# Rebalancing the filler matmuls (`hold`) on the tensor engine across the head, the scan boundary, the row-broadcast stage of the tail, and the expert loop

A Trainium2 kernel in raw Bass, reviewed for correctness before it was run.

## The reference

~~~python
import jax
import jax.numpy as jnp
from jax import lax
import numpy as np
D_MODEL = 1024
BATCH = 1
SEQ = 1024
DEPTH = 1
CTX_LEN = 256
GRID_W = 64
DN_HEADS = 4
DN_DK = 128
DN_DV = 128
SSM_HEADS = 8
SSM_P = 64
SSM_N = 128
SSM_G = 2
CHUNK = 64
CONV_K = 3
N_EXPERTS = 16
EC_CAPACITY_FACTOR = 2
D_EXPERT = 512
EPS = 1e-6
DN_QK = DN_HEADS * DN_DK
DN_VW = DN_HEADS * DN_DV
SSM_DI = SSM_HEADS * SSM_P
SSM_BC = SSM_G * SSM_N
D_MIX = DN_VW + SSM_DI
CONV_SPLITS = (DN_QK, DN_QK, DN_VW, SSM_DI, SSM_BC, SSM_BC)
CONV_CH = sum(CONV_SPLITS)
REST_SPLITS = (DN_VW, SSM_DI, 2 * DN_HEADS, 2 * DN_HEADS, 2 * SSM_HEADS)
D_IN_PROJ = CONV_CH + sum(REST_SPLITS)
kernel_name = "hybrid_dit_deltanet_ssd_ecmoe"
def _split(a, sizes):
    return jnp.split(a, np.cumsum(sizes)[:-1].tolist(), axis=-1)
def _rev(a):
    return a[:, ::-1]
def rms_norm(x, g):
    xf = x.astype(jnp.float32)
    y = xf * lax.rsqrt(jnp.mean(xf * xf, axis=-1, keepdims=True) + EPS)
    return (y * g.astype(jnp.float32)).astype(x.dtype)
def l2_normalize(x):
    xf = x.astype(jnp.float32)
    return xf * lax.rsqrt(jnp.sum(xf * xf, axis=-1, keepdims=True) + EPS)
def modulate(h, shift, scale):
    return h * (1.0 + scale) + shift
def conv_grid(u, w, b):
    bsz, t, ch = u.shape
    rows = t // GRID_W
    img = u.reshape(bsz, rows, GRID_W, ch)
    kern = jnp.transpose(w, (1, 2, 0))[:, :, None, :].astype(u.dtype)
    out = lax.conv_general_dilated(img, kern, window_strides=(1, 1), padding="SAME",
                                   dimension_numbers=("NHWC", "HWIO", "NHWC"),
                                   feature_group_count=ch)
    return out.reshape(bsz, t, ch) + b.astype(u.dtype)
def conv_seq(u, w, b):
    taps = w[:, CONV_K // 2, :].astype(u.dtype)
    t = u.shape[1]
    pad = CONV_K // 2
    up = jnp.pad(u, ((0, 0), (pad, pad), (0, 0)))
    out = sum(up[:, i:i + t] * taps[:, i] for i in range(CONV_K))
    return out + b.astype(u.dtype)
def stream_features(h, w_in, conv_w, conv_b, on_grid):
    bsz, t = h.shape[:2]
    proj = jnp.einsum("btd,de->bte", h, w_in)
    conv_in, rest = proj[..., :CONV_CH], proj[..., CONV_CH:]
    conv = conv_grid if on_grid else conv_seq
    u = jax.nn.silu(conv(conv_in, conv_w, conv_b)).astype(jnp.float32)
    q, k, v, xs, bs, cs = _split(u, CONV_SPLITS)
    dn_z, ssm_z, dn_b, dn_a, ssm_dt = _split(rest.astype(jnp.float32), REST_SPLITS)
    return dict(
        q=l2_normalize(q.reshape(bsz, t, DN_HEADS, DN_DK)) * (DN_DK ** -0.5),
        k=l2_normalize(k.reshape(bsz, t, DN_HEADS, DN_DK)),
        v=v.reshape(bsz, t, DN_HEADS, DN_DV),
        x=xs.reshape(bsz, t, SSM_HEADS, SSM_P),
        B=bs.reshape(bsz, t, SSM_G, SSM_N),
        C=cs.reshape(bsz, t, SSM_G, SSM_N),
        dn_z=dn_z,
        ssm_z=ssm_z,
        dn_b=dn_b.reshape(bsz, t, 2, DN_HEADS),
        dn_a=dn_a.reshape(bsz, t, 2, DN_HEADS),
        ssm_dt=ssm_dt.reshape(bsz, t, 2, SSM_HEADS),
    )
def gated_delta_chunked(q, k, v, beta, logg, S0, with_output):
    bsz, t, nh, dk = k.shape
    dv = v.shape[-1]
    nc = t // CHUNK
    def to_chunks(a):
        a = a.reshape(bsz, nc, CHUNK, nh, *a.shape[3:])
        return jnp.moveaxis(a, (1, 3), (0, 2))
    qc, kc, vc, bc, gc = map(to_chunks, (q, k, v, beta, logg))
    G = jnp.cumsum(gc, axis=-1)
    tri = jnp.tril(jnp.ones((CHUNK, CHUNK), dtype=bool))
    strict = jnp.tril(jnp.ones((CHUNK, CHUNK), dtype=bool), -1)
    decay = jnp.where(tri, jnp.exp(jnp.where(tri, G[..., :, None] - G[..., None, :], 0.0)), 0.0)
    kb = kc * bc[..., None]
    lmat = jnp.where(strict, jnp.einsum("cbhid,cbhjd->cbhij", kb, kc) * decay, 0.0)
    rhs = jnp.concatenate([vc * bc[..., None], kb * jnp.exp(G)[..., None]], axis=-1)
    uw = lax.linalg.triangular_solve(lmat + jnp.eye(CHUNK, dtype=lmat.dtype), rhs,
                                     left_side=True, lower=True, unit_diagonal=True)
    u, w = uw[..., :dv], uw[..., dv:]
    g_last = G[..., -1]
    k_tail = kc * jnp.exp(g_last[..., None] - G)[..., None]
    def step(S, inp):
        u_i, w_i, kt_i, gl_i = inp[:4]
        v_new = u_i - jnp.einsum("bhld,bhdv->bhlv", w_i, S)
        if with_output:
            qg_i, qk_i = inp[4:]
            o = jnp.einsum("bhld,bhdv->bhlv", qg_i, S) + jnp.einsum("bhij,bhjv->bhiv", qk_i, v_new)
        else:
            o = None
        S = S * jnp.exp(gl_i)[..., None, None] + jnp.einsum("bhld,bhlv->bhdv", kt_i, v_new)
        return S, o
    xs = (u, w, k_tail, g_last)
    if with_output:
        qk = jnp.where(tri, jnp.einsum("cbhid,cbhjd->cbhij", qc, kc) * decay, 0.0)
        qg = qc * jnp.exp(G)[..., None]
        xs = xs + (qg, qk)
    S_T, o = lax.scan(step, S0, xs)
    if not with_output:
        return None, S_T
    o = jnp.moveaxis(o, (0, 2), (1, 3)).reshape(bsz, t, nh, dv)
    return o, S_T
def ssd_chunked(x, dt, A, Bm, Cm, h0, with_output):
    bsz, t, nh, hp = x.shape
    ng, ns = Bm.shape[2], Bm.shape[3]
    hpg = nh // ng
    nc = t // CHUNK
    xc = jnp.transpose(x.reshape(bsz, nc, CHUNK, ng, hpg, hp), (1, 0, 3, 4, 2, 5))
    dtc = jnp.transpose(dt.reshape(bsz, nc, CHUNK, ng, hpg), (1, 0, 3, 4, 2))
    Bc = jnp.transpose(Bm.reshape(bsz, nc, CHUNK, ng, ns), (1, 0, 3, 2, 4))
    Cc = jnp.transpose(Cm.reshape(bsz, nc, CHUNK, ng, ns), (1, 0, 3, 2, 4))
    Acs = jnp.cumsum(dtc * A.reshape(ng, hpg, 1), axis=-1)
    xdt = xc * dtc[..., None]
    def step(h, inp):
        B_i, C_i, xdt_i, a_i = inp
        a_last = a_i[..., -1:]
        if with_output:
            y_off = jnp.einsum("bgin,bghnp->bghip", C_i, h) * jnp.exp(a_i)[..., None]
        else:
            y_off = None
        st = jnp.einsum("bgjn,bghjp->bghnp", B_i, xdt_i * jnp.exp(a_last - a_i)[..., None])
        h = h * jnp.exp(a_last)[..., None] + st
        return h, y_off
    hT, y_off = lax.scan(step, h0.reshape(bsz, ng, hpg, ns, hp), (Bc, Cc, xdt, Acs))
    hT = hT.reshape(bsz, nh, ns, hp)
    if not with_output:
        return None, hT
    tri = jnp.tril(jnp.ones((CHUNK, CHUNK), dtype=bool))
    decay = jnp.where(tri, jnp.exp(jnp.where(tri, Acs[..., :, None] - Acs[..., None, :], 0.0)), 0.0)
    scores = jnp.einsum("cbgin,cbgjn->cbgij", Cc, Bc)[:, :, :, None] * decay
    y_diag = jnp.einsum("cbghij,cbghjp->cbghip", scores, xdt)
    y = jnp.transpose(y_diag + y_off, (1, 0, 4, 2, 3, 5)).reshape(bsz, t, nh, hp)
    return y, hT
def dn_inputs(f, d, A_log, dt_bias):
    beta = jax.nn.sigmoid(f["dn_b"][:, :, d])
    logg = -jnp.exp(A_log[d]) * jax.nn.softplus(f["dn_a"][:, :, d] + dt_bias[d])
    args = (f["q"], f["k"], f["v"], beta, logg)
    return tuple(_rev(a) for a in args) if d == 1 else args
def ssd_inputs(f, d, A_log, dt_bias):
    dt = jax.nn.softplus(f["ssm_dt"][:, :, d] + dt_bias[d])
    seq_args = (f["x"], dt, f["B"], f["C"])
    if d == 1:
        seq_args = tuple(_rev(a) for a in seq_args)
    x, dt, Bm, Cm = seq_args
    return x, dt, -jnp.exp(A_log[d]).astype(jnp.float32), Bm, Cm
def merge_heads(f, o_dirs, y_dirs, dn_norm_g, ssm_D, ssm_norm_g, w_out, out_dtype):
    o = o_dirs[0] + o_dirs[1]
    bsz, t = o.shape[:2]
    dn = rms_norm(o, dn_norm_g) * jax.nn.silu(f["dn_z"].reshape(o.shape))
    y = y_dirs[0] + y_dirs[1] + ssm_D[:, None] * f["x"]
    yz = y.reshape(bsz, t, SSM_DI) * jax.nn.silu(f["ssm_z"])
    ssm = rms_norm(yz.reshape(bsz, t, SSM_G, SSM_DI // SSM_G),
                   ssm_norm_g.reshape(SSM_G, SSM_DI // SSM_G)).reshape(bsz, t, SSM_DI)
    mixed = jnp.concatenate([dn.reshape(bsz, t, DN_VW), ssm], axis=-1).astype(out_dtype)
    return jnp.einsum("bte,ed->btd", mixed, w_out)
def hybrid_mixer(h_ctx, h_lat, w_in, conv_w, conv_b, dn_A_log, dn_dt_bias, dn_norm_g,
                 ssm_A_log, ssm_dt_bias, ssm_D, ssm_norm_g, w_out, ctx_out):
    fc = stream_features(h_ctx, w_in, conv_w, conv_b, on_grid=False)
    fl = stream_features(h_lat, w_in, conv_w, conv_b, on_grid=True)
    bsz = h_lat.shape[0]
    dn_c, dn_l, ssm_c, ssm_l = [], [], [], []
    for d in range(2):
        unrev = _rev if d == 1 else (lambda a: a)
        S0 = jnp.zeros((bsz, DN_HEADS, DN_DK, DN_DV), jnp.float32)
        o_c, S_c = gated_delta_chunked(*dn_inputs(fc, d, dn_A_log, dn_dt_bias), S0, ctx_out)
        o_l, _ = gated_delta_chunked(*dn_inputs(fl, d, dn_A_log, dn_dt_bias), S_c, True)
        h0 = jnp.zeros((bsz, SSM_HEADS, SSM_N, SSM_P), jnp.float32)
        y_c, H_c = ssd_chunked(*ssd_inputs(fc, d, ssm_A_log, ssm_dt_bias), h0, ctx_out)
        y_l, _ = ssd_chunked(*ssd_inputs(fl, d, ssm_A_log, ssm_dt_bias), H_c, True)
        dn_l.append(unrev(o_l))
        ssm_l.append(unrev(y_l))
        if ctx_out:
            dn_c.append(unrev(o_c))
            ssm_c.append(unrev(y_c))
    m_lat = merge_heads(fl, dn_l, ssm_l, dn_norm_g, ssm_D, ssm_norm_g, w_out, h_lat.dtype)
    m_ctx = merge_heads(fc, dn_c, ssm_c, dn_norm_g, ssm_D, ssm_norm_g, w_out, h_ctx.dtype) if ctx_out else None
    return m_ctx, m_lat
def ec_moe(h, router_w, w_gate, w_up, w_down):
    bsz, t, _ = h.shape
    cap = EC_CAPACITY_FACTOR * t // N_EXPERTS
    aff = jax.nn.softmax(jnp.einsum("btd,de->bte", h, router_w).astype(jnp.float32), axis=-1)
    gate, idx = lax.top_k(jnp.swapaxes(aff, 1, 2), cap)
    bidx = jnp.arange(bsz)[:, None, None]
    xs = h[bidx, idx]
    hid = jax.nn.silu(jnp.einsum("becd,edf->becf", xs, w_gate)) * jnp.einsum("becd,edf->becf", xs, w_up)
    ye = jnp.einsum("becf,efd->becd", hid, w_down) * gate[..., None].astype(h.dtype)
    return jnp.zeros_like(h).at[bidx, idx].add(ye)
def setup_inputs(seed: int = 0) -> dict:
    key = jax.random.key(seed)
    ks = jax.random.split(key, 24)
    f32 = jnp.float32
    def nrm(k, shape, scale):
        return jax.random.normal(k, shape, f32) * scale
    def a_log(k, shape):
        return jnp.log(jax.random.uniform(k, shape, f32, 1.0, 16.0))
    def dt_bias(k, shape):
        dt = jnp.exp(jax.random.uniform(k, shape, f32, float(np.log(1e-3)), float(np.log(1e-1))))
        return dt + jnp.log(-jnp.expm1(-dt))
    return {
        "x": nrm(ks[0], (BATCH, SEQ, D_MODEL), 1.0),
        "c": nrm(ks[1], (BATCH, D_MODEL), 1.0),
        "ctx": nrm(ks[2], (BATCH, CTX_LEN, D_MODEL), 1.0),
        "c_ctx": nrm(ks[3], (D_MODEL,), 1.0),
        "ada_w": nrm(ks[4], (DEPTH, D_MODEL, 6 * D_MODEL), 0.3 * D_MODEL ** -0.5),
        "ada_b": nrm(ks[5], (DEPTH, 6 * D_MODEL), 0.02),
        "norm_g": 1.0 + nrm(ks[6], (DEPTH, 4, D_MODEL), 0.1),
        "w_in": nrm(ks[7], (DEPTH, D_MODEL, D_IN_PROJ), D_MODEL ** -0.5),
        "conv_w": nrm(ks[8], (DEPTH, CONV_CH, CONV_K, CONV_K), 1.0 / CONV_K),
        "conv_b": nrm(ks[9], (DEPTH, CONV_CH), 0.02),
        "dn_A_log": a_log(ks[10], (DEPTH, 2, DN_HEADS)),
        "dn_dt_bias": dt_bias(ks[11], (DEPTH, 2, DN_HEADS)),
        "dn_norm_g": 1.0 + nrm(ks[12], (DEPTH, DN_DV), 0.1),
        "ssm_A_log": a_log(ks[13], (DEPTH, 2, SSM_HEADS)),
        "ssm_dt_bias": dt_bias(ks[14], (DEPTH, 2, SSM_HEADS)),
        "ssm_D": 1.0 + nrm(ks[15], (DEPTH, SSM_HEADS), 0.1),
        "ssm_norm_g": 1.0 + nrm(ks[16], (DEPTH, SSM_DI), 0.1),
        "w_out": nrm(ks[17], (DEPTH, D_MIX, D_MODEL), D_MIX ** -0.5),
        "router_w": nrm(ks[18], (DEPTH, D_MODEL, N_EXPERTS), D_MODEL ** -0.5),
        "exp_w_gate": nrm(ks[19], (DEPTH, N_EXPERTS, D_MODEL, D_EXPERT), D_MODEL ** -0.5),
        "exp_w_up": nrm(ks[20], (DEPTH, N_EXPERTS, D_MODEL, D_EXPERT), D_MODEL ** -0.5),
        "exp_w_down": nrm(ks[21], (DEPTH, N_EXPERTS, D_EXPERT, D_MODEL), D_EXPERT ** -0.5),
    }
def reference(x, c, ctx, c_ctx, ada_w, ada_b, norm_g, w_in, conv_w, conv_b, dn_A_log, dn_dt_bias,
              dn_norm_g, ssm_A_log, ssm_dt_bias, ssm_D, ssm_norm_g, w_out, router_w,
              exp_w_gate, exp_w_up, exp_w_down):
    s_lat = jax.nn.silu(c)
    s_ctx = jax.nn.silu(c_ctx)
    for l in range(DEPTH):
        last = l == DEPTH - 1
        mod_lat = jnp.split((s_lat @ ada_w[l] + ada_b[l])[:, None, :], 6, axis=-1)
        n_ctx_mod = 2 if last else 6
        mod_ctx = jnp.split((s_ctx @ ada_w[l][:, :n_ctx_mod * D_MODEL]
                             + ada_b[l][:n_ctx_mod * D_MODEL])[None, None, :], n_ctx_mod, axis=-1)
        h_lat = modulate(rms_norm(x, norm_g[l, 0]), mod_lat[0], mod_lat[1])
        h_ctx = modulate(rms_norm(ctx, norm_g[l, 0]), mod_ctx[0], mod_ctx[1])
        m_ctx, m_lat = hybrid_mixer(h_ctx, h_lat, w_in[l], conv_w[l], conv_b[l], dn_A_log[l],
                                    dn_dt_bias[l], dn_norm_g[l], ssm_A_log[l], ssm_dt_bias[l],
                                    ssm_D[l], ssm_norm_g[l], w_out[l], ctx_out=not last)
        x = x + mod_lat[2] * rms_norm(m_lat, norm_g[l, 1])
        h_lat = modulate(rms_norm(x, norm_g[l, 2]), mod_lat[3], mod_lat[4])
        y_lat = ec_moe(h_lat, router_w[l], exp_w_gate[l], exp_w_up[l], exp_w_down[l])
        x = x + mod_lat[5] * rms_norm(y_lat, norm_g[l, 3])
        if not last:
            ctx = ctx + mod_ctx[2] * rms_norm(m_ctx, norm_g[l, 1])
            h_ctx = modulate(rms_norm(ctx, norm_g[l, 2]), mod_ctx[3], mod_ctx[4])
            y_ctx = ec_moe(h_ctx, router_w[l], exp_w_gate[l], exp_w_up[l], exp_w_down[l])
            ctx = ctx + mod_ctx[5] * rms_norm(y_ctx, norm_g[l, 3])
    return x
_drawn_inputs = setup_inputs
def setup_inputs(seed=0):
    import zlib
    import numpy as np
    out = dict(_drawn_inputs(seed))
    spreads = {}
    factors = {'ctx': 31.077,
     'c_ctx': 33.638,
     'conv_b': 3.783,
     'dn_A_log': 3.173,
     'dn_norm_g': 3.249,
     'ssm_D': 30.134,
     'ssm_A_log': 3.371,
     'ssm_dt_bias': 2.968,
     'ssm_norm_g': 3.802}
    for name, (base, spread) in spreads.items():
        noise = np.random.default_rng([zlib.crc32(name.encode()), seed]).standard_normal(out[name].shape)
        drawn = base * np.exp(spread * noise) if base else spread * noise
        out[name] = jnp.asarray(drawn.astype(out[name].dtype))
    for name, factor in factors.items():
        out[name] = (out[name] * factor).astype(out[name].dtype)
    return out
~~~

## The kernel before

This version passed the check below.

Parts that the change does not touch are left out, as marked.

~~~python
from contextlib import ExitStack
import concourse.bass as bass
from concourse import mybir
P = 128
F32 = mybir.dt.float32
U32 = mybir.dt.uint32
ALU = mybir.AluOpType
ACT = mybir.ActivationFunctionType
AX = mybir.AxisListType
EPS = 1e-6
NEG = -1.0e30
def hybrid_block(nc, x, c, ctx, c_ctx, ada_w, ada_b, norm_g, w_in, conv_w, conv_b, dn_A_log, dn_dt_bias,
                 dn_norm_g, ssm_A_log, ssm_dt_bias, ssm_D, ssm_norm_g, w_out, router_w,
                 exp_w_gate, exp_w_up, exp_w_down, out):
    T, D = x.shape[1:]
    TC = ctx.shape[1]
    DN_H, DK, SSM_H, SSM_P, SSM_G, GW = 4, 128, 8, 64, 2, 64
    KD = D // P
    NL, NC = T // P, TC // P
    NT = NL + NC
    TA = T + TC
    E_N, F = exp_w_gate.shape[1], exp_w_gate.shape[3]
    KF = F // P
    CAP = 2 * T // E_N
    GR = T // GW
    QK = DN_H * DK
    DI = SSM_H * SSM_P
    CONV_CH = conv_w.shape[1]
    HPG = SSM_H // SSM_G
    OFF_Q, OFF_K, OFF_V, OFF_X = 0, QK, 2 * QK, 3 * QK
    OFF_B, OFF_C = OFF_X + DI, OFF_X + DI + SSM_G * P
    OFF_Z = CONV_CH
    OFF_GATE = OFF_Z + QK + DI
    NGATE = w_in.shape[2] - OFF_GATE
    GD = DN_H + SSM_H
    BL = 32
    NB = P // BL
    assert NGATE == BL and CAP == P and NGATE == 2 * (2 * DN_H + SSM_H) and D == 8 * P and QK == 512 and DI == 512
    def dram(name, shape):
        return nc.dram_tensor(name, shape, F32, kind="Internal").ap()
# ... lines 41 to 54 left out
    with ExitStack() as es:
        def sb(name, shape, dt=F32):
            return es.enter_context(nc.sbuf_tensor(name, shape, dt))
        sems = {}
        def sem(name):
            if name not in sems:
                sems[name] = es.enter_context(nc.semaphore(name))
# ... lines 62 to 66 left out
        NV = 2 * KD + 6 * KD + 4 * KD + CONV_CH // P + 1 + DI // P
        vcols = sb("vcols", [P, NV])
        V_C, V_CC, V_AB, V_NG = 0, KD, 2 * KD, 8 * KD
        V_CB, V_DG, V_SG = 12 * KD, 12 * KD + CONV_CH // P, 12 * KD + CONV_CH // P + 1
# ... lines 71 to 84 left out
        G = sb("G", [P, NT, 2, GD])
# ... lines 86 to 89 left out
        AREA = 49664
# ... lines 91 to 102 left out
        BT = take(SSM_G * TA).rearrange("p (h t) -> p h t", h=SSM_G)
        CT = take(SSM_G * T).rearrange("p (h t) -> p h t", h=SSM_G)
# ... lines 105 to 112 left out
        ABLK = 4096
        aring = [arena[:, 11000 + i * ABLK:11000 + (i + 1) * ABLK].rearrange("p (k n) -> p k n", k=KD)
                 for i in range(3)]
        NW = 4
        wring = [take(KD * P).rearrange("p (k n) -> p k n", k=KD) for _ in range(NW)]
        GP = (GR + 2) * (GW + 2)
# ... lines 119 to 130 left out
        N_ROW = NT // 4 + 1
        PICK = DN_H * N_ROW - 1
# ... lines 133 to 138 left out
        LB = 256
        NLB = 4 * D // LB
# ... lines 141 to 159 left out
        ps = [es.enter_context(nc.psum_tensor(f"ps{i}", [P, 512], F32)) for i in range(8)]
# ... lines 161 to 166 left out
        NAB = 2 * D // 512
        XB = (4, 5, 6, 7, 0)
# ... lines 169 to 186 left out
        NM = len(tiles)
# ... lines 188 to 198 left out
        XG = [(0, 4), (4, 4), (8, 2)]
# ... lines 200 to 202 left out
        BY_DVE = [m for m in range(NM) if tiles[m][1] == "v" or tiles[m][1] == "x" and tiles[m][2] < 1]
# ... lines 204 to 218 left out
        NOW = [0 if m in (1, 2) else 2 for m in range(NM + 1)]
# ... lines 220 to 228 left out
        N_LATE = [1, 1, 1, 1, 2, 2, 1, 1, 1, 1, 1, 3]
# ... lines 230 to 233 left out
        AUX = {}
# ... lines 235 to 237 left out
        N_AUX = len(AUX)
# ... lines 239 to 279 left out
        DN, SM = slice(0, DN_H), slice(DN_H, GD)
        bA, bB, bC, bD = (ps[0], ps[1]), (ps[2], ps[3]), (ps[4], ps[5]), (ps[6], ps[7])
        NS = NT
        LAST = NS - 1
# ... lines 284 to 306 left out
        def d_reader(use, step):
# ... lines 308 to 313 left out
            return {"yoff": "s_yoff", "ydiag": "s_yd"}[use2], turn(d, n - NC + 1)
        def hold(bank, n):
            steady = cum_mask[:].rearrange("p d n -> p (d n)")
            for _ in range(n):
                nc.tensor.matmul(bank[:, 0:2 * P], ident[:], steady, start=True, stop=True)
        def pe_first(pe):
            pe.wait_ge(sem("pfree"), NM - 1)
            pe.wait_ge(sem("s_at"), 1)
            pe.wait_ge(sem("ld_xy0"), 128)
# ... lines 323 to 325 left out
        def pe_scan(pe):
# ... lines 327 to 386 left out
            def from_state(step):
                d, n = step
                t = tile_of(step)
                D_ = state_bank("yoff", step)
# ... lines 391 to 395 left out
            def from_chunk(step):
                d, n = step
                D_ = state_bank("ydiag", step)
# ... lines 399 to 405 left out
            def to_state(step):
                d, n = step
                t = tile_of(step)
                D_ = state_bank("st", step)
# ... lines 410 to 506 left out
        def dve_scan(dve, link):
# ... lines 508 to 540 left out
            def new_hs(step):
                d, n = step
                dve.wait_ge(sem("s_ts"), turn(d, n + 1))
                D_ = d_bank("st", step)
# ... lines 545 to 762 left out
        h2T = [take(D).rearrange("p (k n) -> p k n", k=KD) for _ in range(2)]
        rowv = take(3 * D).rearrange("p (r n) -> p r n", r=3)
        assert at[0] <= XT0
        at[0] = W0
# ... lines 767 to 791 left out
        NX = 4
        xs = [take(D) for _ in range(NX)]
        xsT = [take(D).rearrange("p (k n) -> p k n", k=KD) for _ in range(2)]
        hid = [take(F) for _ in range(2)]
        hidT = [take(F).rearrange("p (k n) -> p k n", k=KF) for _ in range(2)]
# ... lines 797 to 799 left out
        LE = 2
        EL = E_N - LE
# ... lines 802 to 804 left out
        N_FIRST = 3
# ... lines 806 to 813 left out
        ORD = [NL // 2 - 1 - t // 2 if t % 2 == 0 else NL // 2 + t // 2 for t in range(NL)]
# ... lines 815 to 830 left out
                    sp_.dma_start(dst, src).then_inc(sem(f"m_in{s}"), 16)
                if t >= 2:
                    sp_.wait_ge(sem("x2"), t - 1)
                sp_.dma_start(xr[s], x_t[o]).then_inc(sem(f"xr_in{s}"), 16)
            load(0)
            load(1)
            for step in steps[-2:]:
                scan_store(sp_, step)
            scan_over(sp_)
            for h in range(2):
                sp_.dma_start(wo[:, :, h * 512:(h + 1) * 512], wo_k[:, :, h * 512:(h + 1) * 512])\
                    .then_inc(sem(f"wo_in{h}"), 16)
            for t in range(2, NL):
                load(t)
            sp_.wait_ge(sem("h2ps"), NL)
            sp_.wait_ge(sem("mps"), NL)
            for i in range(2):
                sp_.wait_ge(sem(f"h2_out{i}"), 16 * NL // 2)
            def load_in(e):
                s = e % 2
                for j, src in enumerate((wg_e, wu_e)):
                    if e >= 2:
                        sp_.wait_ge(sem("gu"), 2 * (e - 2) + j + 1)
                    sp_.dma_start(ew[s][j], src[e]).then_inc(sem(f"gu_in{s}"), 16)
            def load_down(e):
                if e >= 2:
                    sp_.wait_ge(sem("down"), e - 1)
                sp_.dma_start(ew[e % 2][2], wd_e[e]).then_inc(sem(f"d_in{e % 2}"), 16)
            load_in(0)
            for e in range(E_N):
                if e == 0:
                    sp_.wait_ge(sem("logit"), NL)
                    sp_.wait_ge(sem("y_zero"), 32 * NL)
                if e + 1 < E_N:
                    load_in(e + 1)
                load_down(e)
            sp_.wait_ge(sem("y_sc"), 16 * EL)
            sp_.wait_ge(sem("x2_out"), 16 * NL)
            for t in range(NL):
                sp_.dma_start(yt[:, t, :], y_t[t]).then_inc(sem(f"tile_in{t // 2}"), 16)
            sp_.wait_ge(sem("out"), 16 * NL)
            sp_.wait_ge(sem("out_rows"), 16 * LE)
        def pe_tail(pe):
            mm, tr = nc.tensor.matmul, nc.tensor.transpose
            pe.wait_ge(sem("s_py"), part(2, steps[-1], 2))
            hold(ps[0], 18)
            scan_over(pe)
            for r in range(4):
                if r >= 2:
                    pe.wait_ge(sem("rowv"), r - 1)
                elif r == 0:
                    pe.wait_ge(sem("rcol"), 1)
                for k in range(KD):
                    last = tr(ps[2 * (r % 2) + k // 4][:, (k % 4) * P:(k % 4 + 1) * P], rcol[:, r, k:k + 1].to_broadcast([P, P]),
                              ident[:])
                last.then_inc(sem("rowps"), 1)
            pe.wait_ge(sem("rowv"), 4)
            def back(t):
                s = t % 2
                pe.wait_ge(sem("h2"), t + 1)
                if t >= 1:
                    pe.wait_ge(sem("h2T"), t)
                for k in range(KD):
                    last = tr(ps[6 + k // 4][:, (k % 4) * P:(k % 4 + 1) * P], h2[s][:, k * P:(k + 1) * P], ident[:])
                last.then_inc(sem("h2ps"), 1)
            def router(t):
                s = t % 2
                pe.wait_ge(sem("h2T"), t + 1)
                if t >= 1:
                    pe.wait_ge(sem("lcopy"), t)
                for k in range(KD):
                    last = mm(ps[1][:, 0:E_N], h2T[s][:, k, :], rw[:, k, :], start=(k == 0), stop=(k == KD - 1))
                last.then_inc(sem("logit"), 1)
            for t in range(NL):
                s = t % 2
                pe.wait_ge(sem("mixed"), t + 1)
                if t >= 3:
                    pe.wait_ge(sem("lcopy"), t - 2)
                for k in range(KD):
                    last = tr(ps[k // 4][:, (k % 4) * P:(k % 4 + 1) * P], fb[s][:, k * P:(k + 1) * P], ident[:])
                last.then_inc(sem("fbT"), 1)
                if t >= 2:
                    back(t - 2)
                pe.wait_ge(sem("mixT"), t + 1)
                pe.wait_ge(sem("mixz"), t + 1)
                if t >= 2:
                    pe.wait_ge(sem("x2"), t - 1)
                for h in range(2):
                    if t == 0:
                        pe.wait_ge(sem(f"wo_in{h}"), 16)
                    for k in range(KD):
                        last = mm(ps[2 + 2 * s + h][:], mixT[s][:, k, :], wo[:, k, h * 512:(h + 1) * 512],
                                  start=(k == 0), stop=(k == KD - 1))
                    if h == 0 and t >= 2:
                        router(t - 2)
                last.then_inc(sem("mps"), 1)
            for t in range(NL - 2, NL):
                back(t)
                router(t)
            pe.wait_ge(sem("route"), 2)
            for q in range(NL // 2):
                last = tr(ps[2][0:E2, cols(q)], aff[:, 2 * q:2 * q + 2, :].rearrange("p s n -> p (s n)"), ident[:])
# ... lines 933 to 938 left out
            tr(ps[1][:, 0:P], pick[:, 1, E_N - 1:E_N].to_broadcast([P, P]), ident[:]).then_inc(sem("affps"), 1)
            hold(ps[0], 5)
            def xs_half(e, h):
                if h == 0:
                    pe.wait_ge(sem(f"xs_in{e % NX}"), 16 * (e // NX + 1))
                if 2 * e + h >= 1:
                    pe.wait_ge(sem("xsT"), 2 * e + h)
                for k in range(KD // 2):
                    last = tr(ps[0][:, k * P:(k + 1) * P], xs[e % NX][:, (4 * h + k) * P:(4 * h + k + 1) * P], ident[:])
                last.then_inc(sem("xsps"), 1)
            def gate_up(e, j):
                s = e % 2
                if j == 0:
                    pe.wait_ge(sem("xsT"), 2 * e + 2)
                    pe.wait_ge(sem(f"gu_in{s}"), 32 * (e // 2 + 1))
                    if e >= 2:
                        pe.wait_ge(sem("hid"), e - 1)
                for k in range(KD):
                    last = mm(ps[gu_bank[s] + j][:], xsT[s][:, k, :], ew[s][j][:, k, :], start=(k == 0), stop=(k == KD - 1))
                last.then_inc(sem("gu"), 1)
            def hid_transposed(e):
                pe.wait_ge(sem("hid"), e + 1)
                if e >= 1:
                    pe.wait_ge(sem("hidT"), e)
                for k in range(KF):
                    last = tr(ps[1][:, k * P:(k + 1) * P], hid[e % 2][:, k * P:(k + 1) * P], ident[:])
                last.then_inc(sem("hidps"), 1)
            def down(e):
                s = e % 2
                pe.wait_ge(sem("hidT"), e + 1)
                pe.wait_ge(sem(f"d_in{s}"), 16 * (e // 2 + 1))
                if e >= 1:
                    pe.wait_ge(sem("ye"), e)
                for h in range(2):
                    for k in range(KF):
                        last = mm(ps[4 + h][:], hidT[s][:, k, :], ew[s][2][:, k, h * 512:(h + 1) * 512],
                                  start=(k == 0), stop=(k == KF - 1))
                last.then_inc(sem("down"), 1)
            xs_half(0, 0)
            xs_half(0, 1)
            for e in range(-1, E_N):
                if e + 1 < E_N:
                    gate_up(e + 1, 0)
                if e + 2 < E_N:
                    xs_half(e + 2, 0)
                if e >= 0:
                    hid_transposed(e)
                if e == E_N - 1:
                    pe.wait_ge(sem("xsT"), 2 * E_N)
                    hold(ps[0], 6)
                    pe.wait_ge(sem("ye"), EL + 1)
                    for h in range(2):
                        last = mm(ps[gu_bank[EL % 2] + h][:], same, ye[EL % 2][:, h * 512:(h + 1) * 512], start=True, stop=True)
                    last.then_inc(sem("affps"), 1)
                if e + 1 < E_N:
                    gate_up(e + 1, 1)
                if e + 2 < E_N:
                    xs_half(e + 2, 1)
                if e >= 0:
                    down(e)
        def act_tail(act):
            a = nc.scalar.activation
            scan_over(act)
            def sqrt_of(src, dst, n, name, c):
                a(dst, src, ACT.Sqrt, scale=1.0 / n, bias=eps1[:]).then_inc(sem(name), c)
            def front(t):
                s = t % 2
                act.wait_ge(sem("merged"), t + 1)
                for h in range(DN_H):
                    a(sqj[:, h * P:(h + 1) * P], fb[s][:, h * P:(h + 1) * P], ACT.Square, accum_out=sq[s][:, h:h + 1])
                for g in range(SSM_G):
                    last = a(sqj[:, QK + g * 256:QK + (g + 1) * 256], fb[s][:, QK + g * 256:QK + (g + 1) * 256],
                             ACT.Square, accum_out=sq[s][:, DN_H + g:DN_H + g + 1])
                last.then_inc(sem("fsqrt"), 1)
                act.wait_ge(sem("fsqrt"), 2 * t + 1)
                for h in range(DN_H):
                    a(rs[s][:, h:h + 1], sq[s][:, h:h + 1], ACT.Sqrt, scale=1.0 / P, bias=epq[:, ORD[t], h:h + 1])
                sqrt_of(sq[s][:, DN_H:DN_H + SSM_G], rs[s][:, DN_H:DN_H + SSM_G], DI // SSM_G, "fsqrt", 1)
            def mix_t(t):
                s = t % 2
                act.wait_ge(sem("fbT"), t + 1)
                if t >= 2:
                    act.wait_ge(sem("mps"), t - 1)
                for k in range(4):
                    last = a(mixT[s][:, 4 + k, :], ps[1][:, k * P:(k + 1) * P], ACT.Copy,
                             scale=vcols[:, V_SG + k:V_SG + k + 1])
                last.then_inc(sem("mixT"), 1)
            def back_sum(t):
                s = t % 2
                act.wait_ge(sem("mps"), t + 1)
                if t >= 1:
                    act.wait_ge(sem("bsq"), 5 * t)
                for h in range(2):
                    a(sqj[:, h * 512:(h + 1) * 512], ps[2 + 2 * s + h][:], ACT.Square, accum_out=sm[s][:, h:h + 1])\
                        .then_inc(sem("bsq"), 1)
# ... lines 1034 to 1064 left out
            def xs_copy(e, h):
                act.wait_ge(sem("xsps"), 2 * e + h + 1)
                if e >= 2 and h == 0:
                    act.wait_ge(sem("gu"), 2 * e - 2)
                a(xsT[e % 2][:, 4 * h:4 * h + 4, :], heads(ps[0][:]), ACT.Copy).then_inc(sem("xsT"), 1)
            def root_of(i, src):
                a(sqj, src, ACT.Square, accum_out=ssq[:, i:i + 1]).then_inc(sem("ysq"), 1)
# ... lines 1072 to 1097 left out
        def dve_tail(dve, link):
# ... lines 1099 to 1134 left out
            def back_x2(t):
# ... lines 1136 to 1138 left out
                for h in range(2):
                    hs_ = slice(h * 512, (h + 1) * 512)
                    ins = v.scalar_tensor_tensor(x2[:, ORD[t], hs_], ps[2 + 2 * s + h][:], sm[s][:, 2:3], rowv[:, 0, hs_],
                                                 ALU.mult, ALU.mult)
                link(ins)
                dve.wait_ge(sem(f"xr_in{s}"), 16 * (t // 2 + 1))
                v.tensor_tensor(x2[:, ORD[t], :], x2[:, ORD[t], :], xr[s], ALU.add).then_inc(sem("x2"), 1)
            def back_h2(t):
# ... lines 1147 to 1149 left out
                if t >= 2:
                    dve.wait_ge(sem(f"h2_out{s}"), 16 * (t // 2))
                    dve.wait_ge(sem("h2ps"), t - 1)
                link(v.scalar_tensor_tensor(h2[s], x2[:, ORD[t], :], sm[s][:, 3:4], rowv[:, 1, :], ALU.mult, ALU.mult))
                v.tensor_tensor(h2[s], h2[s], rowv[:, 2, :], ALU.add).then_inc(sem("h2"), 1)
            front(0)
            for r in range(4):
                dve.wait_ge(sem("rowps"), r + 1)
                dst = rowv[:, r, :] if r < 3 else row5
                v.tensor_copy(dst[:, 0:512], ps[2 * (r % 2)][:])
                v.tensor_copy(dst[:, 512:D], ps[2 * (r % 2) + 1][:]).then_inc(sem("rowv"), 1)
            for t in range(NL + 2):
                if t < NL:
# ... lines 1163 to 1244 left out
        def pool_tail(pool):
# ... lines 1246 to 1289 left out
            for i in range(LE):
# ... lines 1291 to 1293 left out
                p.indirect_dma_start(out_rows, bass.IndirectOffsetOnAxis(ap=idxT[:, EL + i:EL + i + 1], axis=0), yr[i], None)\
                    .then_inc(sem("out_rows"), 16)
        N_C1 = 13
        GRP = P // BL
        block = es.enter_context(nc.Block())
# ... lines 1299 to 1310 left out
        N_VROWS = 7
# ... lines 1312 to 1318 left out
        N_STAGED = staged(None)
# ... lines 1320 to 1431 left out
        def _(pool):
            p = nc.gpsimd
            chain = [0]
            def link(ins):
                chain[0] += 1
                ins.then_inc(sem("pool_chain"), 1)
                pool.wait_ge(sem("pool_chain"), chain[0])
            p.memset(ident[:], 0.0).then_inc(sem("c1"), 1)
            p.memset(ones[:], 1.0).then_inc(sem("c1"), 1)
            p.memset(neg_mask[:], 0.0).then_inc(sem("c1"), 1)
            p.memset(cum_mask[:], 1.0).then_inc(sem("c1"), 1)
            p.memset(spad, 0.0).then_inc(sem("c1"), 1)
            pool.wait_ge(sem("c1"), 5)
            p.affine_select(out=ident[:], in_=ident[:], compare_op=ALU.not_equal, fill=1.0,
                            base=0, pattern=[[-1, P]], channel_multiplier=1).then_inc(sem("c1"), 1)
            for d, s in ((0, 1), (1, -1)):
                p.affine_select(out=neg_mask[:, d, :], in_=neg_mask[:, d, :], compare_op=ALU.is_ge,
                                fill=NEG, base=0, pattern=[[s, P]], channel_multiplier=-s)\
                    .then_inc(sem("c1"), 1)
                p.affine_select(out=cum_mask[:, d, :], in_=cum_mask[:, d, :], compare_op=ALU.is_ge,
                                fill=0.0, base=0, pattern=[[s, P]], channel_multiplier=-s)\
                    .then_inc(sem("c1"), 1)
            p.memset(pickone[:, 0:PICK], 0.0).then_inc(sem("c1"), 1)
            p.memset(pickone[:, PICK:PICK + 1], 1.0).then_inc(sem("c1"), 1)
            p.memset(pickone[:, PICK + 1:], 0.0).then_inc(sem("c1"), 1)
            p.memset(zero, 0.0).then_inc(sem("zero"), 1)
            def late_load(b):
# ... lines 1459 to 1480 left out
            link(p.affine_select(out=kb1, in_=kb, compare_op=ALU.is_ge, fill=0.0, base=-1, pattern=lower, channel_multiplier=0))
            link(p.affine_select(out=kb, in_=kb, compare_op=ALU.is_ge, fill=0.0, base=-1, pattern=upper, channel_multiplier=0))
            link(p.affine_select(out=kbc[CTX0], in_=kbc[CTX0], compare_op=ALU.is_ge, fill=0.0, base=-1, pattern=upper,
                                 channel_multiplier=0))
            p.affine_select(out=kbc[CTX1], in_=kbc[CTX1], compare_op=ALU.is_ge, fill=0.0, base=-1, pattern=lower,
                            channel_multiplier=0).then_inc(sem("c1"), 1)
            pool_scan(pool)
            pool_tail(pool)
        @block.tensor
        def _(pe):
            mm, tr = nc.tensor.matmul, nc.tensor.transpose
            pe.wait_ge(sem("c1"), 6)
            pe.wait_ge(sem("small_in"), 16 * len(small))
            nc.tensor.transpose(ps[0][:, 0:NV], vrows, ident[0:NV, 0:NV]).then_inc(sem("vT"), 1)
            nc.tensor.matmul(ps[1][:, 0:56], ones[0:1, :], srow[0:1, :], start=True, stop=True)\
                .then_inc(sem("vT"), 1)
            pe.wait_ge(sem("head_a"), 2)
            def mod_cols(rows, j0, j1, bank):
                pe.wait_ge(sem("vcols"), rows)
                for j in range(j0, j1):
                    last = mm(bank[:, 2 * j:2 * j + 2], mrow[:, j * P:(j + 1) * P], fold[:, 0:2], start=True, stop=True)
                last.then_inc(sem("vT"), 1)
            def ada(b):
                pe.wait_ge(sem(f"ada_in{b % 3}"), 16 * (b // 3 + 1))
                if b >= 2:
                    pe.wait_ge(sem("vcols"), 2 + b - 1)
                for k in range(KD):
                    rows = slice(BL * (k % GRP), BL * (k % GRP + 1))
                    last = mm(ps[2 + b % 2][rows, :], spad[:, k, :], aring[b % 3][:, k, :], start=(k < GRP), stop=(k >= KD - GRP))
                    if b == NAB - 1 and k == 2:
                        mod_cols(5, 0, 12, ps[1])
                last.then_inc(sem("ada_used"), 1)
            def x_turned(g):
                t0, nt = XG[g]
                pe.wait_ge(sem("xn"), t0 + nt)
                for k in range(KD):
                    n = g * KD + k
                    if len(XB) <= n < len(XB) + KD:
                        pe.wait_ge(sem("head_v"), n - len(XB) + 1)
                    elif n >= len(XB) + KD:
                        pe.wait_ge(sem("head_a"), 2 + n - len(XB) - KD + 1)
                    for i in range(nt):
                        last = tr(ps[XB[n % len(XB)]][:, i * P:(i + 1) * P], xall[:, t0 + i, k * P:(k + 1) * P], ident[:])
                    last.then_inc(sem("vT"), 1)
            ada(0)
            pe.wait_ge(sem("c1"), N_C1)
            hold(ps[1], 3)
            x_turned(0)
            ada(1)
            x_turned(1)
            x_turned(2)
            ada(2)
            hold(ps[1], 5)
            ada(3)
            arrived(pe, 0)
            for k in range(KD):
                if k % 2 == 0:
                    pe.wait_ge(sem("head_v"), KD + k // 2 + 1)
                else:
                    pe.wait_ge(sem("head_a"), 2 + 2 * KD + k // 2 + 1)
                for gi, (o, w) in enumerate(parts_of(0)):
                    last = mm(ps[gi][:, 0:w], wring[1][:, k, :], hT[:, k, o:o + w], start=(k == 0), stop=(k == KD - 1))
                if k == 0:
                    mod_cols(7, 12, 16, ps[3])
            last.then_inc(sem("w_used"), 1)
            pe.wait_ge(sem("w_in0"), 16)
            for bank, (o, w) in zip((ps[6], ps[7], ps[5][:, 256:512]), parts_of(0)):
                for k in range(KD):
                    rows = slice(BL * (k % GRP), BL * (k % GRP + 1))
                    last = mm(bank[rows, 0:w], wring[0][:, k, 0:NGATE], hT[:, k, o:o + w], start=(k < GRP), stop=(k >= KD - GRP))
            last.then_inc(sem("w_used"), 1)
            def do_jobs(m, which):
                for job in jobs[m][which]:
                    kind, i, part = job
                    aux = AUX[job]
                    if aux >= 2:
                        pe.wait_ge(sem("aux_used"), aux - 1)
                    bank = ps[6 + aux % 2]
                    if kind == "gates":
                        pe.wait_ge(sem("head_a"), 2 + 2 * KD + KD // 2 + 1)
                        for t in range(NT):
                            last = mm(bank[:, t * NGATE:(t + 1) * NGATE], graw[:, cols(t)], fold, start=True, stop=True)
                    elif kind == "sums":
                        pe.wait_ge(sem("g_dve"), 4)
                        pe.wait_ge(sem("c1"), N_C1)
                        for d in range(2):
                            mm(bank[:, d * NT * GD:(d + 1) * NT * GD], cum_mask[:, d, :], ga[:, :, d, :], start=True, stop=True)
                        last = mm(bank[:, 240:480], ones[:], ga[:].rearrange("p t d g -> p (t d g)"), start=True, stop=True)
                    elif kind == "grow" and i == 0:
                        pe.wait_ge(sem("g_act"), 5)
                        for k, src in enumerate((G, eG)):
                            for half in range(2):
                                last = tr(bank[0:NT * GD, (2 * k + half) * P:(2 * k + half + 1) * P],
                                          src[:, half * NT // 2:(half + 1) * NT // 2].rearrange("p t d g -> p (t d g)"),
                                          ident[:])
                    elif kind == "grow":
                        pe.wait_ge(sem("g_dve"), 11)
                        for w in range(2):
# ... lines 1579 to 1584 left out
                    elif kind == "ssq":
                        pe.wait_ge(sem("silu"), n_conv(i) + 1)
                        pe.wait_ge(sem("c1"), N_C1)
                        nt = NT if tiles[i][3] else NL
                        for t in range(nt):
# ... lines 1590 to 1602 left out
                            last = tr(bank[:, cols(q)], zbuf[z_slot(i)][:, cols(4 * part + q)], ident[:])
                    elif kind == "ktok":
                        pe.wait_ge(sem("silu"), i + 1)
                        t0, nt = XG[part]
                        for q in range(nt):
                            last = tr(bank[:, cols(q)], kT[:, i, cols(t0 + q)], ident[:])
                    elif kind == "kk":
                        pe.wait_ge(sem("silu"), DN_H)
                        for h in range(DN_H):
                            last = mm(bank[:, cols(h)], kT[:, h, cols(i)], kT[:, h, cols(i)], start=True, stop=True)
                    elif kind == "qk":
                        pe.wait_ge(sem("silu"), n_conv(M_Q3) + 1)
                        for h in range(DN_H):
                            last = mm(bank[:, cols(h)], kT[:, h, cols(i)], qT[:, h, cols(i)], start=True, stop=True)
                    elif kind == "cb":
                        pe.wait_ge(sem("silu"), n_conv(M_Z0))
                        for q in range(2):
                            for g in range(SSM_G):
                                last = mm(bank[:, cols(2 * q + g)], BT[:, g, cols(2 * i + q)], CT[:, g, cols(2 * i + q)],
                                          start=True, stop=True)
                    elif kind == "late":
                        pe.wait_ge(sem("late"), NLB // 4 * (i + 1))
                        for q in range(8):
                            last = mm(bank[:, q:q + 1], lsum[(4 * i + q // 2) % 8][:, (q % 2) * P:(q % 2 + 1) * P], ones[:, 0:1],
                                      start=True, stop=True)
                    last.then_inc(sem("aux"), 1)
            def then(m, gi):
                return slice(NOW[m], NOW[m] + 2) if gi == 0 else slice(NOW[m] + 2, None)
            for m in range(NM + 1):
                if 1 <= m < NM:
                    arrived(pe, m)
                    if m >= 2:
                        pe.wait_ge(sem("pfree"), m - 1)
                    for gi, (o, w) in enumerate(parts_of(m)):
                        for k in range(KD):
                            last = mm(ps[3 * (m % 2) + gi][:, 0:w], wring[(m + 1) % NW][:, k, :],
                                      hT[:, k, o:o + w], start=(k == 0), stop=(k == KD - 1))
                        if gi == len(parts_of(m)) - 1:
                            last.then_inc(sem("w_used"), 1)
                        if gi < 2:
                            do_jobs(m - 1, then(m - 1, gi) if m > 1 else slice(gi, gi + 1))
                if m == NM:
                    pe_first(pe)
                if m >= 1:
                    do_jobs(m, slice(0, NOW[m] if m < NM - 1 else None))
            pe.wait_ge(sem("pfree"), NM - 1)
            hold(ps[1], 4)
            pe.wait_ge(sem("pfree"), NM)
            pe.wait_ge(sem("aux_used"), N_AUX)
            pe.wait_ge(sem("loaded"), 16 * 12)
            pe.wait_ge(sem("zero"), 1 + DN_H)
            pe_scan(pe)
            pe_tail(pe)
        @block.scalar
        def _(act):
            a = nc.scalar.activation
            for dst, src in small[:N_VROWS]:
                act.dma_start(dst, src).then_inc(sem("small_in"), 16)
            act.wait_ge(sem("vcols"), 2)
            act.wait_ge(sem("c1"), 5)
            for j, v0 in enumerate((V_C, V_CC)):
                nc.scalar.activation(silu_c[:, :, j], vcols[:, v0:v0 + KD], ACT.Silu)
                nc.scalar.activation(spad[:, :, j], vcols[:, v0:v0 + KD], ACT.Silu).then_inc(sem("head_a"), 1)
            for t in range(NT):
                act.wait_ge(sem(f"tile_in{t // 2}"), 32)
                nc.scalar.activation(squares, xall[:, t, :], ACT.Square,
                                     accum_out=ssq[:, t:t + 1]).then_inc(sem("rms"), 1)
                act.wait_ge(sem("rms"), 2 * t + 1)
                nc.scalar.activation(rstd[:, t:t + 1], ssq[:, t:t + 1], ACT.Sqrt, scale=1.0 / D, bias=eps1[:])\
                    .then_inc(sem("rms"), 1)
            for g, (t0, nt) in list(enumerate(XG))[1:]:
                for k in range(KD):
                    n = g * KD + k
                    act.wait_ge(sem("vT"), 2 + n + 1)
                    a(hT[:, k, t0 * P:(t0 + nt) * P], ps[XB[n % len(XB)]][:, 0:nt * P], ACT.Copy).then_inc(sem("head_a"), 1)
            act.wait_ge(sem("head_v"), KD)
            act.wait_ge(sem("head_a"), 2 + 2 * KD)
            for k in range(1, KD, 2):
                act.wait_ge(sem("vcols"), 6 + 2 * (k // 4))
                for j, part in ((0, slice(0, T)), (1, slice(T, TA))):
                    last = a(hT[:, k, part], hT[:, k, part], ACT.Identity, bias=mods[:, k, j:j + 1], scale=gain1[:, k, j:j + 1])
                last.then_inc(sem("head_a"), 1)
            def gates_first():
                act.wait_ge(sem("g_dve"), 2)
                a(beta_f, beta_f, ACT.Exp).then_inc(sem("g_act"), 1)
                a(gb[:], gb[:], ACT.Exp).then_inc(sem("g_act"), 1)
                a(gneg[:], sbc[:, 24:48].rearrange("p (d g) -> p d g", d=2), ACT.Exp).then_inc(sem("g_act"), 1)
                act.wait_ge(sem("g_dve"), 3)
                a(eG[:], G[:], ACT.Ln).then_inc(sem("g_act"), 1)
                act.wait_ge(sem("lnb"), 1)
                a(lnp, lnp, ACT.Ln).then_inc(sem("lnb"), 1)
            def gates_second():
# ... lines 1695 to 1698 left out
            def take_tile(m):
                if m < NM and is_conv(m):
# ... lines 1701 to 1708 left out
                    for gi in range(2):
                        last = a(cin_l[ci % 2][:, 1 + 8 * gi:9 + 8 * gi, 1:1 + GW],
                                 ps[3 * (m % 2) + gi][:].rearrange("p (r c) -> p r c", c=GW), ACT.Copy)
                    last.then_inc(sem("pfree"), 1)
                elif m < NM:
                    zi = n_z(m)
# ... lines 1715 to 1724 left out
                    act.wait_ge(sem("zact"), zi + 1)
                    act.sem_inc(sem("pfree"), 1)
                    if tiles[m][1] == "zd":
                        act.dma_start(zt_dram[tiles[m][2]], zbuf[z_slot(m)]).then_inc(sem(f"zb_out{zi % 2}"), 16)
# ... lines 1729 to 1834 left out
        def _(dve):
# ... lines 1836 to 1843 left out
            for i in range(2):
                v.memset(cin_l[i], 0.0).then_inc(sem("pad"), 1)
                v.memset(cin_c[i], 0.0).then_inc(sem("pad"), 1)
            dve.wait_ge(sem("c1"), 6)
            link(v.tensor_tensor(fold, ident[:, 0:BL], ident[:, BL:2 * BL], ALU.add))
            for q in range(2, GRP):
# ... lines 1850 to 1948 left out
            def conv(m):
# ... lines 1950 to 1961 left out
                if has_ctx:
                    dve.wait_ge(sem("cin_c"), sum(tiles[j][3] for j in range(m + 1)))
                    link(v.tensor_scalar(acc[:, T:TA], cin_c[ci % 2][:, 0:TC], tp[:, 3:4], None, ALU.mult))
                    for j in (1, 2):
                        link(v.scalar_tensor_tensor(acc[:, T:TA], cin_c[ci % 2][:, j:j + TC], tp[:, 3 + j:4 + j],
                                                    acc[:, T:TA], ALU.mult, ALU.add))
                dve.wait_ge(sem("pfree"), m + 1)
                link(v.tensor_scalar(accg, cin_l[ci % 2][:, 0:GR, 0:GW], tp[:, 0:1], None, ALU.mult))
                for j in range(1, 9):
# ... lines 1971 to 2005 left out
            ALL = slice(0, P)
# ... lines 2007 to 2017 left out
            link(slots(lambda pp, d, back: v.tensor_tensor(
                yo4[pp, d], yo4[pp, d], b32[pp, d][:, ::back].unsqueeze(2).to_broadcast([pp.stop - pp.start, BL, BL]), ALU.mult)))
            dve.wait_ge(sem("c1"), N_C1 + 1)
            ins = slots(lambda pp, d, back: v.tensor_tensor(
                yo_f[pp, d], yo_f[pp, d], ((kb_f, kb1_f, kbc_f)[d])[pp][:, ::back], ALU.mult))
# ... lines 2023 to 2054 left out
def kernel(**inputs):
# ... lines 2056 to 2063 left out
    args = [nc.dram_tensor(n, arrays[n].shape, mybir.dt.from_np(arrays[n].dtype), kind="ExternalInput").ap()
            for n in names]
    out = nc.dram_tensor("out", arrays["x"].shape, F32, kind="ExternalOutput").ap()
# ... lines 2067 to 2070 left out
~~~

## The change

The kernel issues dummy matmuls through `hold` so that TensorE stays active, and its clock warm, while it waits on other engines. This change redistributes them. Filler that no longer pays is dropped after `ada(0)`, before `pe_scan` and before the last expert's combine, and the run at the start of `pe_tail` is shortened. A new run of seven covers the wait between the row-broadcast transposes and the first output tile. The waits that belonged to the removed filler go with it or move to the filler that remains.

~~~diff
--- before.py
+++ after.py
@@ -872,9 +872,9 @@
             sp_.wait_ge(sem("out_rows"), 16 * LE)
         def pe_tail(pe):
             mm, tr = nc.tensor.matmul, nc.tensor.transpose
             pe.wait_ge(sem("s_py"), part(2, steps[-1], 2))
-            hold(ps[0], 18)
+            hold(ps[0], 16)
             scan_over(pe)
             for r in range(4):
                 if r >= 2:
                     pe.wait_ge(sem("rowv"), r - 1)
@@ -883,8 +883,10 @@
                 for k in range(KD):
                     last = tr(ps[2 * (r % 2) + k // 4][:, (k % 4) * P:(k % 4 + 1) * P], rcol[:, r, k:k + 1].to_broadcast([P, P]),
                               ident[:])
                 last.then_inc(sem("rowps"), 1)
+            pe.wait_ge(sem("rowv"), 2)
+            hold(ps[0], 7)
             pe.wait_ge(sem("rowv"), 4)
             def back(t):
                 s = t % 2
                 pe.wait_ge(sem("h2"), t + 1)
@@ -983,10 +985,8 @@
                     xs_half(e + 2, 0)
                 if e >= 0:
                     hid_transposed(e)
                 if e == E_N - 1:
-                    pe.wait_ge(sem("xsT"), 2 * E_N)
-                    hold(ps[0], 6)
                     pe.wait_ge(sem("ye"), EL + 1)
                     for h in range(2):
                         last = mm(ps[gu_bank[EL % 2] + h][:], same, ye[EL % 2][:, h * 512:(h + 1) * 512], start=True, stop=True)
                     last.then_inc(sem("affps"), 1)
@@ -1522,15 +1522,14 @@
                     for i in range(nt):
                         last = tr(ps[XB[n % len(XB)]][:, i * P:(i + 1) * P], xall[:, t0 + i, k * P:(k + 1) * P], ident[:])
                     last.then_inc(sem("vT"), 1)
             ada(0)
-            pe.wait_ge(sem("c1"), N_C1)
-            hold(ps[1], 3)
             x_turned(0)
             ada(1)
             x_turned(1)
             x_turned(2)
             ada(2)
+            pe.wait_ge(sem("c1"), N_C1)
             hold(ps[1], 5)
             ada(3)
             arrived(pe, 0)
             for k in range(KD):
@@ -1644,10 +1643,8 @@
                 if m == NM:
                     pe_first(pe)
                 if m >= 1:
                     do_jobs(m, slice(0, NOW[m] if m < NM - 1 else None))
-            pe.wait_ge(sem("pfree"), NM - 1)
-            hold(ps[1], 4)
             pe.wait_ge(sem("pfree"), NM)
             pe.wait_ge(sem("aux_used"), N_AUX)
             pe.wait_ge(sem("loaded"), 16 * 12)
             pe.wait_ge(sem("zero"), 1 + DN_H)
~~~

## The check

The check is the build for the chip, then a run in the instruction-level simulator with its race detector on. The run must end, and the outputs must be finite and agree with the reference within bounds. The ways it can end:

A. it passes
B. a data race: two accesses to the same memory (SBUF, PSUM or DRAM) that nothing orders, a PSUM bank conflict among them
C. a semaphore race: a wait that different increments can meet, or an increment or clear that is not ordered with a wait and can change what the wait sees
D. deadlock or hang: instructions wait on each other for ever, whether the build finds the cycle, the simulator stops, or the run times out
E. NaN or inf turns up in an output or on the way
F. wrong values: finite, but they differ from the reference by more than the check allows
G. a read of memory that was never written or still holds another tile's data, or an access out of bounds
H. the build refuses the kernel: no space, an operand or instruction that the hardware rules do not allow, or a check of the builder such as low-precision accumulation
I. the chip stops the program with an error

## The review, before the run

Each `hold(bank, n)` writes `bank[:, 0:2 * P]` with `start=True`. The data is junk, so the bank must hold nothing that anyone still needs. The questions are whether each added `hold` has a free bank, and whether each removed wait was ordering anything else.

**Row-broadcast stage in `pe_tail` (least trusted).** The loop over `r` fills `ps[2 * (r % 2) + k // 4]`:
- r=0 and r=2 use ps[0] and ps[1].
- r=1 and r=3 use ps[2] and ps[3].

VectorE drains in the same order. It does `dve.wait_ge(sem("rowps"), r + 1)`, copies `ps[2 * (r % 2)][:]` and then the next bank, and increments `rowv` on the second copy. So `rowv` = 1 means r=0 is drained, 2 means r=1, 3 means r=2 and 4 means r=3.

The new code is `pe.wait_ge(sem("rowv"), 2)` and then `hold(ps[0], 7)`. The r=3 trip already waited for `rowv >= r - 1 = 2`, so this wait adds nothing. At that point ps[0] holds columns 0:512 of row r=2. VectorE reads them after `rowps >= 3`, and only `rowv >= 3` proves that read is over.

Nothing orders the filler's write of `ps[0][:, 0:256]` against `v.tensor_copy(dst[:, 0:512], ps[2 * (r % 2)][:])` for r=2. The later `pe.wait_ge(sem("rowv"), 4)` comes after the filler, too late to help.

Timing may hide it. The r=2 copy can start as soon as `rowv` reaches 2, while PE still has eight r=3 transposes to issue, so the values may survive. That is not an ordering. If VectorE is late, `rowv[:, 2, :]`, the row that `back_h2` adds to `h2`, gets products of `ident` and `cum_mask` in columns 0:256. On the chip, PE writing a bank and quadrant while VectorE reads it is also the collision that the Trainium skill's PSUM page describes. A race detector should report this pair whatever the simulated times are.

**Start of `pe_tail`.** 18 fillers become 16, with the same bank and the same preceding `s_py` wait. Safe.

**Head.** `pe.wait_ge(sem("c1"), N_C1)` moves from before `x_turned(0)` to before `hold(ps[1], 5)`.
- `x_turned` needs `ident`, which the earlier `c1 >= 6` covers (five memsets, then the identity select). It also needs `xall`, covered by `xn`.
- `ada` needs `spad`, covered by `head_a >= 2`, and `aring`, covered by `ada_in`.
- Only `hold` needs `cum_mask`, and its wait still precedes it. Increments 5 + 1 + 4 + 3 = 13 match `N_C1`.
- The remaining `hold` on ps[1] still comes before `mod_cols(5, 0, 12, ps[1])`, which is inside `ada(3)`. The small values placed in ps[1] earlier come before the `head_a` and `vcols` waits, as in the passing version.

**Before `pe_scan`.** The dropped `pfree >= NM - 1` is implied by the next line, `pfree >= NM`, and `pe_first` has waited for it too. The dropped filler left only junk in ps[1].

**Expert loop.** The dropped `xsT >= 2 * E_N` was already met: `gate_up(E_N - 1, 0)`, issued in the trip e = E_N - 2, waits for `2 * e + 2 = 32` with e = 15. The matmul with `same` still waits for `ye >= EL + 1`. Its banks `gu_bank[EL % 2] + h` were released by the `hid` wait in `hid_transposed`.

**Counts and hangs.** `hold` increments no semaphore, and no increment was removed. The new wait for 2 is already met, so no deadlock and no semaphore race is added.

**Build, shapes, reads.** The operands are the `ident` and `cum_mask` slices already used by earlier fillers. The output is 256 fp32 columns, inside one bank. Both inputs were written long before, so no unwritten memory is read.

**After the new filler.** The first `fbT` transposes reuse ps[0] and ps[1] after `rowv >= 4`. Safe.

The unresolved pair is the new filler's write of ps[0] against VectorE's r=2 read. The correct threshold there is 3, or a bank that no pending row occupies.

Chances: A 3%, B 91%, C 1%, D 1%, E 0.5%, F 2.5%, G 0.5%, H 0.3%, I 0.2%.

Forecast: B

## The result

The version failed with a data race.

~~~text
PsumBankConflict: PSUM bank conflict (core 0): PE WRITE(ps0) and the earlier DVE READ(ps0) both use PSUM bank 0, partitions 0-31, and nothing orders them: the earlier instruction is DVE instruction #808 and engine PE is only synchronized with DVE instructions through #807. Two engines may not access one 2048-byte PSUM bank within the same 32-partition quadrant at the same time, reads included and whether or not their bytes overlap (here partitions 0-127 on DVE and 0-127 on PE): the bank is one single-ported RAM per partition and the hardware does not arbitrate. On trn2 the NEFF runs to completion and NRT reports TRAINIUM_NC_ERROR_TYPE_PSUM_COLLISION (NRT_EXEC_COMPLETED_WITH_ERR, code 1004), a colliding read can return corrupted data and a colliding Activation or DVE write is mostly dropped; measured for every pairing of a PE write, an Activation read or write and a DVE read or write in one block, clean across quadrants and across banks. Order the two with a semaphore wait, or put them on different banks. (neuron-cc's scheduler fences such pairs, in a pass concourse does not run; Tile serializes the accesses to each PSUM bank.)
Prior Instruction I-8645 : DVE TensorCopy wait:S[rowps]>=3 out=[dt.float32@arena_set+16384:[[49664, 128], [1, 512]]] in=[dt.float32@ps0_set:[[512, 128], [1, 512]]] 
Current Instruction I-4245 :  PE Matmult wait:S[rowv]>=2 out=[dt.float32@ps0_set:[[512, 128], [1, 256]]] in=[dt.float32@cum_mask_set:[[256, 128], [1, 256]], dt.float32@ident_set:[[128, 128], [1, 128]]] start_tensor_calc=True stop_tensor_calc=True tile_size=(128, 128) tile_position=(0, 0) 
~~~

## The repair

A later version passed the same check. Against the failing version:

~~~diff
--- before.py
+++ after.py
@@ -879,19 +879,19 @@
                 if r >= 2:
                     pe.wait_ge(sem("rowv"), r - 1)
                 elif r == 0:
                     pe.wait_ge(sem("rcol"), 1)
                 for k in range(KD):
                     last = tr(ps[2 * (r % 2) + k // 4][:, (k % 4) * P:(k % 4 + 1) * P], rcol[:, r, k:k + 1].to_broadcast([P, P]),
                               ident[:])
                 last.then_inc(sem("rowps"), 1)
             pe.wait_ge(sem("rowv"), 2)
-            hold(ps[0], 7)
+            hold(ps[4], 7)
             pe.wait_ge(sem("rowv"), 4)
             def back(t):
                 s = t % 2
                 pe.wait_ge(sem("h2"), t + 1)
                 if t >= 1:
                     pe.wait_ge(sem("h2T"), t)
                 for k in range(KD):
                     last = tr(ps[6 + k // 4][:, (k % 4) * P:(k % 4 + 1) * P], h2[s][:, k * P:(k + 1) * P], ident[:])
                 last.then_inc(sem("h2ps"), 1)
~~~

## Why

**The fault** is the pair of lines added after the row-broadcast loop in `pe_tail`:

- `pe.wait_ge(sem("rowv"), 2)`
- `hold(ps[0], 7)`

**Who uses the banks.** Trip r of the TensorE loop transposes into `ps[2 * (r % 2) + k // 4]`. Trips 0 and 2 therefore fill ps[0] and ps[1], and trips 1 and 3 fill ps[2] and ps[3]. VectorE drains each trip with two copies. It first waits for `rowps` to reach r + 1, then reads `ps[2 * (r % 2)]`, then reads the next bank and increments `rowv`.

| `rowv` reaches | last copy known done | next VectorE copy |
|---|---|---|
| 1 | r=0, ps[1] | r=1, ps[2] |
| 2 | r=1, ps[3] | r=2, ps[0] |
| 3 | r=2, ps[1] | r=3, ps[2] |
| 4 | r=3, ps[3] | none of this loop |

A wait for 2 therefore proves that VectorE has finished r=1 and nothing later. The very next VectorE instruction is the r=2 read of ps[0], the bank that `hold` writes. The wait also adds no order, because trip r=3 already waited for `r - 1`, which is 2.

**The tool's message.** It shows this boundary. The VectorE `TensorCopy` carries `wait:S[rowps]>=3`, which is r + 1 for r=2, and it reads 512 columns of `ps0_set`. It is instruction #808, and PE is "only synchronized with DVE instructions through #807". By the loop order, #807 is the r=1 copy that raises `rowv` to 2. The PE `Matmult` carries `wait:S[rowv]>=2` and writes 256 columns of `ps0_set` from `ident` and `cum_mask`, so it belongs to the new `hold`.

The report calls the VectorE read "earlier", so in the simulated run the read came before the write. The detector objects because nothing enforces that order. The wait for `rowv` 4 comes after the filler and cannot protect it.

The bytes overlap too, in columns 0:256. A filler running first would put junk into `rowv[:, 2, :]`, which `back_h2` adds to `h2`.

**The repair** changes one thing: `hold(ps[0], 7)` becomes `hold(ps[4], 7)`. The row stage uses ps[0] to ps[3] only. The next visible use of ps[4] is the TensorE matmul for t=1 into `ps[2 + 2 * s + h]`, a later instruction of the same engine that begins with `start=(k == 0)`. The filler therefore no longer touches a bank with a row-stage read pending. This is a cure and does not merely silence the check.

The wait for 2 remains and is still redundant. Keeping ps[0] and waiting for `rowv` 3 would also order the pair (not run).

**Lines with no part in the fault.** These are the shortened first filler, the moved `c1` wait, and the filler dropped from the head, before `pe_scan` and in the expert loop. They all stand unchanged in the version that passed.

**Not settled.** Earlier scan readers of ps[4] must be finished by then. That rests on lines left out, `scan_over` among them, and on the later version passing. Whether any value came out wrong in the failing run is not shown.

## On a chip

Yes, it could do harm: the Trainium skill's PSUM page reports that a TensorE write and a VectorE read of one bank and quadrant at the same time raise `PSUM_COLLISION` and mostly return wrong data to the reader. Even without overlap in time, by the code a late VectorE copy would read filler in columns 0:256. How often the two would meet on a chip is not shown.

## The review in hindsight

The review was right. The deciding step was turning the semaphore count into a statement about one bank: "`rowv` = 1 means r=0 is drained, 2 means r=1, 3 means r=2 and 4 means r=3". Set beside the bank formula, this left the r=2 read of ps[0] uncovered.

The review also noticed that the new wait repeats the one in trip r=3 and that the wait for 4 stands after the filler. It kept apart the two questions of whether the values would survive and whether the order is enforced. The report bears that out: the read came earlier in the run and was flagged all the same. The threshold of 3 or a free bank, which the review named as remedies, agrees with the repair, which took a free bank.

Its clearances of the other hunks hold, since the passing version keeps them.

## What to carry to other kernels

Dummy matmuls are real PSUM writes: when one is added or moved, list the last access to its bank on every other engine and check that the waits before it cover those very accesses. With two sets of banks in alternation, work out which trip each semaphore value proves finished, because a value that frees one set may leave the other still to be read. A wait that repeats one the same engine has already passed, on a semaphore not cleared or lowered in between, orders nothing new. A read that happened to come before another engine's write in the simulator is still a race if nothing orders the two.
